# Starting the expert-input products during the top-k search: AHEAD raised to 8, first two peer_u chunks staged in expert_v, PSUM banks exchanged

A Trainium2 kernel in raw Bass, reviewed for correctness before it was run.

## The reference

~~~python
import math
import jax, jax.numpy as jnp
from jax import lax
import numpy as np
D_MODEL = 1024
BATCH = 1
SEQ = 256
DEPTH = 2
HEAD_DIM = 64
A_HEADS = D_MODEL // (2 * HEAD_DIM)
DILATED_BRANCHES = ((128, 1), (512, 4), (2048, 16))
DIFF_HALF = 64
DIFF_VDIM = 2 * DIFF_HALF
B_HEADS = D_MODEL // (2 * DIFF_VDIM)
C_HEADS = D_MODEL // HEAD_DIM
Q_BLOCK = 128
N_BUCKETS = 32
MAX_DISTANCE = 2048
BIAS_HEADS = A_HEADS + B_HEADS
PEER_HEADS = 8
N_KEYS = 128
N_EXPERTS = N_KEYS * N_KEYS
PEER_TOPK = 16
PEER_KEY_HALF = 128
PEER_CHUNK = 128
RMS_EPS = 1e-6
NEG_INF = -1e30
FORGET_BIAS_INIT = 3.0
A_WIDTH = A_HEADS * HEAD_DIM
B_QK_WIDTH = B_HEADS * 2 * DIFF_HALF
B_V_WIDTH = B_HEADS * DIFF_VDIM
EVEN_IN = 3 * A_WIDTH + 2 * B_QK_WIDTH + B_V_WIDTH
EVEN_MIX = A_WIDTH + B_V_WIDTH
C_WIDTH = C_HEADS * HEAD_DIM
ODD_IN = 3 * C_WIDTH + C_HEADS
kernel_name = 'hybrid_dilated_diff_fox_peer'
def rms_norm(x, g):
    x32 = x.astype(jnp.float32)
    y = x32 * lax.rsqrt(jnp.mean(x32 * x32, axis=-1, keepdims=True) + RMS_EPS)
    return (y * g.astype(jnp.float32)).astype(x.dtype)
def t5_bucket(dist):
    max_exact = N_BUCKETS // 2
    d = jnp.maximum(dist, 1).astype(jnp.float32)
    large = max_exact + (jnp.log(d / max_exact) / math.log(MAX_DISTANCE / max_exact)
                         * (N_BUCKETS - max_exact)).astype(jnp.int32)
    large = jnp.minimum(large, N_BUCKETS - 1)
    return jnp.where(dist < max_exact, dist, large)
def split_heads(t, n_heads):
    b, s, _ = t.shape
    return t.reshape(b, s, n_heads, -1).transpose(0, 2, 1, 3)
def sweep_query_blocks(fn, q):
    b, h, s, dq = q.shape
    nb = s // Q_BLOCK
    qb = q.reshape(b, h, nb, Q_BLOCK, dq).transpose(2, 0, 1, 3, 4)
    out = lax.map(lambda a: fn(a[0], a[1]), (jnp.arange(nb, dtype=jnp.int32), qb))
    out = out.transpose(1, 0, 3, 2, 4)
    return out.reshape(b, s, h * out.shape[-1])
def dilated_attention(q, k, v, bias_table):
    scale = HEAD_DIM ** -0.5
    branch_offs = [d * jnp.arange(w // d + 1, dtype=jnp.int32) for (w, d) in DILATED_BRANCHES]
    branch_bias = [bias_table[t5_bucket(o)].T for o in branch_offs]
    def block(bi, qblk):
        pos = bi * Q_BLOCK + jnp.arange(Q_BLOCK, dtype=jnp.int32)
        outs, lses = [], []
        for offs, bb in zip(branch_offs, branch_bias):
            idx = pos[:, None] - offs[None, :]
            valid = idx >= 0
            idx = jnp.maximum(idx, 0)
            kg = k[:, :, idx]
            vg = v[:, :, idx]
            logits = jnp.einsum('bhqd,bhqnd->bhqn', qblk, kg).astype(jnp.float32) * scale
            logits = jnp.where(valid, logits + bb[None, :, None, :].astype(jnp.float32), NEG_INF)
            lse = jax.nn.logsumexp(logits, axis=-1, keepdims=True)
            p = jnp.exp(logits - lse)
            outs.append(jnp.einsum('bhqn,bhqnd->bhqd', p.astype(v.dtype), vg).astype(jnp.float32))
            lses.append(lse)
        wts = jax.nn.softmax(jnp.stack(lses), axis=0)
        return jnp.sum(wts * jnp.stack(outs), axis=0).astype(v.dtype)
    return sweep_query_blocks(block, q)
def diff_attention(q, k, v, bias_table, lam, lam_init, ln_g):
    scale = DIFF_HALF ** -0.5
    s = q.shape[2]
    kpos = jnp.arange(s, dtype=jnp.int32)
    k1, k2 = k[..., :DIFF_HALF], k[..., DIFF_HALF:]
    def block(bi, qblk):
        qpos = bi * Q_BLOCK + jnp.arange(Q_BLOCK, dtype=jnp.int32)
        dist = qpos[:, None] - kpos[None, :]
        causal = dist >= 0
        bias = bias_table[t5_bucket(jnp.maximum(dist, 0))].transpose(2, 0, 1).astype(jnp.float32)
        def attn_map(qh, kh):
            l = jnp.einsum('bhqd,bhkd->bhqk', qh, kh).astype(jnp.float32) * scale + bias[None]
            return jax.nn.softmax(jnp.where(causal, l, NEG_INF), axis=-1)
        a = attn_map(qblk[..., :DIFF_HALF], k1) - lam * attn_map(qblk[..., DIFF_HALF:], k2)
        o = jnp.einsum('bhqk,bhkd->bhqd', a.astype(v.dtype), v)
        return (rms_norm(o, ln_g) * (1.0 - lam_init)).astype(v.dtype)
    return sweep_query_blocks(block, q)
def forgetting_attention(q, k, v, fg_logit):
    scale = HEAD_DIM ** -0.5
    s = q.shape[2]
    kpos = jnp.arange(s, dtype=jnp.int32)
    c = jnp.cumsum(jax.nn.log_sigmoid(fg_logit.astype(jnp.float32)), axis=-1)
    def block(bi, qblk):
        qpos = bi * Q_BLOCK + jnp.arange(Q_BLOCK, dtype=jnp.int32)
        causal = kpos[None, :] <= qpos[:, None]
        cq = lax.dynamic_slice_in_dim(c, bi * Q_BLOCK, Q_BLOCK, axis=2)
        l = jnp.einsum('bhqd,bhkd->bhqk', qblk, k).astype(jnp.float32) * scale
        l = l + cq[..., :, None] - c[..., None, :]
        p = jax.nn.softmax(jnp.where(causal, l, NEG_INF), axis=-1)
        return jnp.einsum('bhqk,bhkd->bhqd', p.astype(v.dtype), v)
    return sweep_query_blocks(block, q)
def even_mixer(h, w_in, w_out, rel_bias, lam_params, ln_g, layer):
    p = h @ w_in
    qa = split_heads(p[..., :A_WIDTH], A_HEADS)
    ka = split_heads(p[..., A_WIDTH:2 * A_WIDTH], A_HEADS)
    va = split_heads(p[..., 2 * A_WIDTH:3 * A_WIDTH], A_HEADS)
    off = 3 * A_WIDTH
    qb = split_heads(p[..., off:off + B_QK_WIDTH], B_HEADS)
    off = off + B_QK_WIDTH
    kb = split_heads(p[..., off:off + B_QK_WIDTH], B_HEADS)
    off = off + B_QK_WIDTH
    vb = split_heads(p[..., off:], B_HEADS)
    lam_init = 0.8 - 0.6 * math.exp(-0.3 * layer)
    lp = lam_params.astype(jnp.float32)
    lam = jnp.exp(jnp.sum(lp[0] * lp[1])) - jnp.exp(jnp.sum(lp[2] * lp[3])) + lam_init
    oa = dilated_attention(qa, ka, va, rel_bias[:, :A_HEADS])
    ob = diff_attention(qb, kb, vb, rel_bias[:, A_HEADS:], lam, lam_init, ln_g)
    return jnp.concatenate([oa, ob], axis=-1) @ w_out
def odd_mixer(h, w_in, b_f, w_out):
    p = h @ w_in
    q = split_heads(p[..., :C_WIDTH], C_HEADS)
    k = split_heads(p[..., C_WIDTH:2 * C_WIDTH], C_HEADS)
    v = split_heads(p[..., 2 * C_WIDTH:3 * C_WIDTH], C_HEADS)
    fg = (p[..., 3 * C_WIDTH:] + b_f).transpose(0, 2, 1)
    return forgetting_attention(q, k, v, fg) @ w_out
def peer_ffn(h, wq, subkeys, u, v):
    b, s, d = h.shape
    t = b * s
    ht = h.reshape(t, d)
    q = (ht @ wq).reshape(t, PEER_HEADS, 2, PEER_KEY_HALF)
    sc = jnp.einsum('thcd,hcnd->thcn', q, subkeys).astype(jnp.float32)
    top_s, top_i = lax.top_k(sc, PEER_TOPK)
    cand_s = (top_s[:, :, 0, :, None] + top_s[:, :, 1, None, :]).reshape(t, PEER_HEADS, -1)
    cand_i = (top_i[:, :, 0, :, None] * N_KEYS + top_i[:, :, 1, None, :]).reshape(t, PEER_HEADS, -1)
    best_s, best_j = lax.top_k(cand_s, PEER_TOPK)
    idx = jnp.take_along_axis(cand_i, best_j, axis=-1)
    gate = jax.nn.softmax(best_s, axis=-1)
    nc = t // PEER_CHUNK
    xs = (ht.reshape(nc, PEER_CHUNK, d),
          idx.reshape(nc, PEER_CHUNK, PEER_HEADS * PEER_TOPK),
          gate.reshape(nc, PEER_CHUNK, PEER_HEADS * PEER_TOPK).astype(h.dtype))
    def chunk(a):
        xc, ic, gc = a
        act = jax.nn.gelu(jnp.einsum('cd,ced->ce', xc, u[ic]), approximate=False)
        return jnp.einsum('ce,ced->cd', gc * act, v[ic])
    return lax.map(chunk, xs).reshape(b, s, d)
def setup_inputs(seed: int = 0) -> dict:
    key = jax.random.key(seed)
    ks = jax.random.split(key, 16)
    n_even = (DEPTH + 1) // 2
    n_odd = DEPTH // 2
    nrm = jax.random.normal
    f32 = jnp.float32
    return {
        'x': nrm(ks[0], (BATCH, SEQ, D_MODEL), f32),
        'norm_mix_g': 1.0 + 0.02 * nrm(ks[1], (DEPTH, D_MODEL), f32),
        'norm_ffn_g': 1.0 + 0.02 * nrm(ks[2], (DEPTH, D_MODEL), f32),
        'final_norm_g': 1.0 + 0.02 * nrm(ks[3], (D_MODEL,), f32),
        'rel_bias': 0.5 * nrm(ks[4], (N_BUCKETS, BIAS_HEADS), f32),
        'even_w_in': nrm(ks[5], (n_even, D_MODEL, EVEN_IN), f32) * D_MODEL ** -0.5,
        'even_w_out': nrm(ks[6], (n_even, EVEN_MIX, D_MODEL), f32) * EVEN_MIX ** -0.5,
        'diff_lambda': 0.1 * nrm(ks[7], (n_even, 4, DIFF_HALF), f32),
        'diff_ln_g': 1.0 + 0.02 * nrm(ks[8], (n_even, DIFF_VDIM), f32),
        'odd_w_in': nrm(ks[9], (n_odd, D_MODEL, ODD_IN), f32) * D_MODEL ** -0.5,
        'odd_b_f': FORGET_BIAS_INIT + 0.5 * nrm(ks[10], (n_odd, C_HEADS), f32),
        'odd_w_out': nrm(ks[11], (n_odd, C_WIDTH, D_MODEL), f32) * C_WIDTH ** -0.5,
        'peer_wq': nrm(ks[12], (DEPTH, D_MODEL, PEER_HEADS * 2 * PEER_KEY_HALF), f32) * D_MODEL ** -0.5,
        'peer_subkeys': nrm(ks[13], (DEPTH, PEER_HEADS, 2, N_KEYS, PEER_KEY_HALF), f32) * PEER_KEY_HALF ** -0.5,
        'peer_u': nrm(ks[14], (DEPTH, N_EXPERTS, D_MODEL), f32) * D_MODEL ** -0.5,
        'peer_v': nrm(ks[15], (DEPTH, N_EXPERTS, D_MODEL), f32) * PEER_HEADS ** -0.5,
    }
def reference(x, norm_mix_g, norm_ffn_g, final_norm_g, rel_bias, even_w_in, even_w_out,
              diff_lambda, diff_ln_g, odd_w_in, odd_b_f, odd_w_out, peer_wq, peer_subkeys,
              peer_u, peer_v):
    for layer in range(DEPTH):
        h = rms_norm(x, norm_mix_g[layer])
        i = layer // 2
        if layer % 2 == 0:
            x = x + even_mixer(h, even_w_in[i], even_w_out[i], rel_bias,
                               diff_lambda[i], diff_ln_g[i], layer)
        else:
            x = x + odd_mixer(h, odd_w_in[i], odd_b_f[i], odd_w_out[i])
        h = rms_norm(x, norm_ffn_g[layer])
        x = x + peer_ffn(h, peer_wq[layer], peer_subkeys[layer], peer_u[layer], peer_v[layer])
    return rms_norm(x, final_norm_g)
_drawn_inputs = setup_inputs
def setup_inputs(seed=0):
    import zlib
    import numpy as np
    out = dict(_drawn_inputs(seed))
    spreads = {}
    factors = {}
    for name, (base, spread) in spreads.items():
        noise = np.random.default_rng([zlib.crc32(name.encode()), seed]).standard_normal(out[name].shape)
        drawn = base * np.exp(spread * noise) if base else spread * noise
        out[name] = __import__('jax').numpy.asarray(drawn.astype(out[name].dtype))
    for name, factor in factors.items():
        out[name] = (out[name] * factor).astype(out[name].dtype)
    return out
~~~

## The kernel before

This version passed the check below.

Parts that the change does not touch are left out, as marked.

~~~python
import math
import numpy as np
import concourse.bass as bass
from concourse import mybir
from contextlib import ExitStack
P = 128
D = 1024
KT = D // P
SEQ = 256
TT = SEQ // P
LAYERS = 2
A_HEADS, B_HEADS, C_HEADS = 8, 4, 16
BIAS_HEADS = A_HEADS + B_HEADS
BUCKETS, MAX_DISTANCE = 32, 2048
BRANCHES = ((128, 1), (512, 4), (2048, 16))
HEAD = 64
SCALE = HEAD ** -0.5
UNITS = D // P
UW = 3 * P
HEADS, TOPK, NKEYS = 8, 16, 128
HALVES = 2 * HEADS
SUM_BLOCKS = ((0, 1, 16), (1, 3, 8), (4, 12, 4))
SUMS_AT = tuple(sum(r * w for _, r, w in SUM_BLOCKS[:j]) for j in range(len(SUM_BLOCKS) + 1))
SUMS = SUMS_AT[-1]
EPS = 1e-6
LAM_INIT = 0.8 - 0.6 * math.exp(-0.3 * 0)
MASKED = -1e30
LOWEST = -3.0e38
SPAN = SEQ + P - 1
TOK_GROUP = 4
HOT_SLOTS = 4
AHEAD = 6
TOK_BODY = TOK_GROUP * HOT_SLOTS
TOK_HALF = TOK_BODY // 2
F32 = mybir.dt.float32
F32R = mybir.dt.float32r
BF16 = mybir.dt.bfloat16
U32 = mybir.dt.uint32
ALU = mybir.AluOpType
ACT = mybir.ActivationFunctionType
AX_X = mybir.AxisListType.X
class NormSems:
    def __init__(self, sem):
        self.sq = sem("norm_sumsq")
        self.ms = sem("norm_meansq")
        self.root = sem("norm_root")
        self.hn = sem("norm_scaled")
        self.tr = sem("norm_transposed")
        self.hT = sem("norm_hT")
class ExpertSems:
    def __init__(self, sem):
# ... lines 52 to 54 left out
        self.wq_split = sem("wq_lo_ready")
        self.u_loaded = [sem("u%d_loaded" % b) for b in range(2)]
        self.v_loaded = [sem("v%d_loaded" % b) for b in range(2)]
        self.u_hi = sem("u_hi_ready")
        self.u_split = sem("u_lo_ready")
        self.v_hi = sem("v_hi_ready")
        self.v_split = sem("v_lo_ready")
# ... lines 62 to 110 left out
def build(nc, a):
    with ExitStack() as ctx:
        def sb(name, shape, dt=F32):
            return ctx.enter_context(nc.sbuf_tensor(name, shape, dt))
        def sem(name):
            return ctx.enter_context(nc.semaphore(name))
# ... lines 117 to 165 left out
        ps = ctx.enter_context(nc.psum_tensor("ps", [P, 8, 512], F32))
# ... lines 167 to 252 left out
        MIX, FFN, LAST = [0, 2], [1, 3], 2 * LAYERS
        norms = NormSems(sem)
        ex = ExpertSems(sem)
        L = [LayerSems(sem, "L%d_" % n) for n in range(LAYERS)]
        bias_row = nc.dram_tensor("bias_row", (BIAS_HEADS, SPAN), F32, kind="Internal").ap()
        cum_row = nc.dram_tensor("cum_row", (C_HEADS, SEQ), F32, kind="Internal").ap()
        bias_src = bass.AP(tensor=bias_row.tensor, offset=0, ap=[[1, P], [SPAN, BIAS_HEADS], [1, SEQ]])
        CONSTS = 4 + 2 * LAYERS
        FLIP_BANKS = (6, 7, 0, 1, 2, 3)
        def free(u):
            return u + 1
        def done(u):
            return u + 2
        def credit(eng, *sems):
            for x in sems:
                eng.sem_inc(x, 1)
        def over_pairs(eng, n, body, before_last=None):
            if n == 0:
                with eng.Fori(0, 2) as i:
                    body("B", i, False)
                body("A", 2, False)
                if before_last:
                    before_last()
                body("A", 3, True)
            else:
                with eng.Fori(0, 3) as i:
                    body("C", i, False)
                body("C", 3, True)
        def summed(tt):
            return ps[:, 2 * tt:2 * tt + 2, :].rearrange("p b c -> p (b c)")
        def tile_half(t, tt, half):
            return t[:, 4 * half:4 * half + 4, tt * P:(tt + 1) * P]
        block = ctx.enter_context(nc.Block())
        @block.sync
        def _(sp):
            for tt in range(TT):
                sp.dma_start(x[:, tt, :], a["x"][0, tt * P:(tt + 1) * P, :]).then_inc(s_x[tt], 16)
            sp.dma_start(row_in[0:BUCKETS, 0:SPAN], a["c_bucket"]).then_inc(s_row, 16)
            sp.dma_start(row_out[0:BUCKETS, 0:BIAS_HEADS], a["rel_bias"]).then_inc(s_row, 16)
            sp.dma_start(row_mask[0:BIAS_HEADS, 0:SPAN], a["c_rowmask"]).then_inc(s_row, 16)
            sp.dma_start(ident[:, :], a["c_ident"]).then_inc(s_const, 16)
            sp.dma_start(flip, a["c_flip"]).then_inc(s_const, 16)
            for n in range(LAYERS):
                sp.dma_start(gains[:, 2 * n, :], a["mix_g"][n]).then_inc(s_const, 16)
                sp.dma_start(gains[:, 2 * n + 1, :], a["ffn_g"][n]).then_inc(s_const, 16)
            sp.dma_start(lam_in[:, :], a["diff_lambda"].partition_broadcast(P)).then_inc(s_const, 16)
            sp.dma_start(ln_g, a["diff_ln_g"].partition_broadcast(P)).then_inc(s_const, 16)
            for n in range(LAYERS):
                s = L[n]
# ... lines 302 to 304 left out
                if n > 0:
                    sp.wait_ge(ex.product, n * NKEYS)
                load_unit(0)
                if n == 0:
# ... lines 309 to 316 left out
                else:
                    sp.dma_start(tri, a["c_tri"]).then_inc(s_fgw, 16)
                    sp.dma_start(mask8, a["c_mask8"]).then_inc(s_fgw, 16)
                    load_unit(1)
                    sp.wait_ge(s_cumrow, 1)
                    sp.dma_start(cum_row, cumT_row[0:C_HEADS, :]).then_inc(s_cumst, 16)
                    sp.wait_ge(s_cumst, 16)
                    sp.dma_start(cumT8, cum_row.rearrange("h t -> (h t)").partition_broadcast(P)
                                 .rearrange("p (h t) -> p h t", h=C_HEADS)).then_inc(s_cumld, 16)
                with sp.Fori(1, UNITS // 2) as i:
                    for b in range(2):
                        sp.wait_ge(s.v_projected, 2 * i + b - 1)
                        sp.dma_start(w_unit[:, b, :, 2 * P:], a["w_value"][n, 2 * i + b])\
                          .then_inc(s.w_loaded[b], 16)
                        sp.wait_ge(ex.unit_split, n * UNITS + 2 * i + b - 1)
                        sp.dma_start(w_unit[:, b, :, 0:2 * P], a["w_qk"][n, 2 * i + b])\
                          .then_inc(s.w_loaded[b], 16)
                sp.dma_start(w_out, a["w_out"][n]).then_inc(s.wo_loaded, 16)
                sp.wait_ge(s.qk_projected, UNITS)
                for c in range(2):
                    sp.dma_start(expert_u[:, c], a["w_query"][n, c]).then_inc(s.wq_loaded[c], 16)
                sp.wait_ge(s.x_mid, TT)
                sp.dma_start(subkeys, a["subkeys"][n]).then_inc(s.sk_loaded, 16)
                with sp.Fori(1, HEADS) as i:
                    for c in range(2):
                        sp.wait_ge(ex.wq_split, n * HALVES + 2 * (i - 1) + c + 1)
                        sp.dma_start(expert_u[:, c], a["w_query"][n, 2 * i + c]).then_inc(s.wq_loaded[c], 16)
                for b in range(2):
                    sp.wait_ge(ex.wq_split, (n + 1) * HALVES - 1 + b)
                    sp.dma_start(expert_u[:, b], a["peer_u"][n, b]).then_inc(ex.u_loaded[b], 16)
                    sp.dma_start(expert_v[:, b, :], a["peer_v"][n][:, b, :]).then_inc(ex.v_loaded[b], 16)
                def reload_u(i, b):
                    sp.wait_ge(ex.u_split, n * NKEYS + 2 * (i - 1) + b + 1)
                    sp.dma_start(expert_u[:, b], a["peer_u"][n, 2 * i + b]).then_inc(ex.u_loaded[b], 16)
                def reload_v(i, b):
                    sp.wait_ge(ex.v_split, n * NKEYS + 2 * (i - 1) + b + 1)
                    sp.dma_start(expert_v[:, b, :], a["peer_v"][n][:, 2 * i + b, :]).then_inc(ex.v_loaded[b], 16)
                with sp.Fori(1, AHEAD // 2 + 1) as i:
                    for b in range(2):
                        reload_u(i, b)
                with sp.Fori(1, AHEAD // 2 + 1) as i:
                    for b in range(2):
                        reload_v(i, b)
                with sp.Fori(AHEAD // 2 + 1, NKEYS // 2) as i:
                    for b in range(2):
                        reload_u(i, b)
                        reload_v(i, b)
            sp.wait_ge(ex.v_split, LAYERS * NKEYS)
            sp.dma_start(expert_v[:, 0, :], a["final_g"].partition_broadcast(P)).then_inc(s_fgain, 16)
            for tt in range(TT):
                sp.wait_ge(s_y, tt + 1)
                sp.dma_start(a["y"][0, tt * P:(tt + 1) * P, :], h[:, tt, :]).then_inc(s_out, 16)
            sp.wait_ge(s_out, 16 * TT)
        @block.tensor
        def _(pe):
            def turn(src, tt, bank, done):
                for kt in range(KT):
                    c = (kt % 4) * P
                    last = pe.transpose(ps[:, bank + 2 * tt + kt // 4, c:c + P], src[:, tt, kt * P:(kt + 1) * P],
                                        ident[:, :])
                    if kt % 4 == 3:
                        last.then_inc(done, 1)
            def project_unit(s, n, b, u, i, between=None):
                pe.wait_ge(s.w_loaded[b], 32 * (i + 1))
                pe.wait_ge(s.v_copied, free(u))
                for tt in range(TT):
                    for kt in range(KT):
# ... lines 384 to 386 left out
                if between:
                    between()
                pe.wait_ge(s.qk_copied, free(u))
                pe.wait_ge(ex.unit_hi, n * UNITS + u + 1)
                pe.wait_ge(ex.hT_split, 2 * TT * (MIX[n] + 1))
# ... lines 392 to 403 left out
            def attend(s, kind, b, u):
                pe.wait_ge(s.qk_copied, done(u))
                for m in range(2):
                    r = slice(m * HEAD, (m + 1) * HEAD)
                    pe.wait_ge(s.pt_copied[m], free(u))
                    pe.matmul(ps[:, 6 + m, 0:P], qkT[r, b, 0:P], qkT[r, b, SEQ:SEQ + P], start=True, stop=True)
                    pe.matmul(ps[:, 6 + m, P:3 * P], qkT[r, b, P:SEQ], qkT[r, b, SEQ:2 * SEQ],
                              start=True, stop=True).then_inc(s.scores[m], 1)
            def combine(s, kind, b, u):
                for m in range(2):
# ... lines 414 to 418 left out
                pe.wait_ge(s.v_copied, done(u))
                pe.wait_ge(s.o_normed, free(u))
                w = P if kind == "B" else HEAD
                for m in range(2):
# ... lines 423 to 434 left out
            pe.matmul(ps[0:BIAS_HEADS, 5, 0:SPAN], row_out[0:BUCKETS, 0:BIAS_HEADS], row_in[0:BUCKETS, 0:SPAN],
                      start=True, stop=True).then_inc(s_rowmm, 1)
            pe.wait_ge(s_const, 16 * CONSTS)
            for n in range(LAYERS):
# ... lines 439 to 467 left out
                if n == 0:
                    pe.wait_ge(s_bias, 16)
                    for j, bank in enumerate(FLIP_BANKS):
                        pe.matmul(ps[:, bank, :], flip, hankel[:, 2 * j:2 * j + 2, :].rearrange("p h k -> p (h k)"),
                                  start=True, stop=True).then_inc(s_flip, 1)
                    pe.wait_ge(s_flipped, 2)
                def pair(kind, i, last_pair):
# ... lines 475 to 481 left out
                def mix(tt, half):
# ... lines 483 to 486 left out
                    last.then_inc(s.mixed, 1)
                pe.wait_ge(s.o_normed, free(UNITS))
                for tt in range(TT):
                    turn(o_rows, tt, 0, s.o_tr)
# ... lines 491 to 504 left out
                with pe.Fori(0, HEADS) as i:
                    for c in range(2):
                        pe.wait_ge(ex.wq_hi, n * HALVES + 2 * i + c + 1)
                        pe.wait_ge(s.q_copied[c], free(i))
                        for kt in range(KT):
                            for t in (hT_hi, hT_lo):
# ... lines 511 to 513 left out
                        for kt in range(KT):
                            last = pe.matmul(ps[:, 4 + c, 0:SEQ], u_lo[:, c, kt, :], hT_hi[:, kt, :],
                                             start=False, stop=(kt == KT - 1))
                        last.then_inc(s.q_ready[c], 1)
                    for c in range(2):
                        pe.wait_ge(s.q_copied[c], done(i))
                        if c == 0:
                            pe.wait_ge(s.sc_read, free(i))
                        for tt in range(TT):
                            last = pe.matmul(ps[:, 6 + c, tt * P:(tt + 1) * P], qTs[:, c, tt * P:(tt + 1) * P],
                                             subkeys[:, 2 * i + c, :], start=True, stop=True)
                        last.then_inc(s.sc_ready[c], 1)
                for tt in range(TT):
                    for half in range(2):
                        last = pe.matmul(ps[:, 2 * tt + half, :], ident[:, :], x[:, tt, half * 512:(half + 1) * 512],
                                         start=True, stop=False)
                last.then_inc(ex.seeded, 1)
                first = n * NKEYS
                def experts_in(b, c, bank):
                    pe.wait_ge(ex.u_hi, c + 1)
                    for kt in range(KT):
                        for t in (hT_hi, hT_lo):
                            pe.matmul(ps[:, bank, 0:SEQ], u_hi[:, b, kt, :], t[:, kt, :],
                                      start=(kt == 0 and t is hT_hi), stop=False)
                    pe.wait_ge(ex.u_split, c + 1)
                    for kt in range(KT):
                        last = pe.matmul(ps[:, bank, 0:SEQ], u_lo[:, b, kt, :], hT_hi[:, kt, :],
                                         start=False, stop=(kt == KT - 1))
                    last.then_inc(ex.act_ready, 1)
                pe.wait_ge(s.sc_read, free(HEADS))
                for b in range(2):
                    experts_in(b, first + b, 6 + b)
                with pe.Fori(1, AHEAD // 2) as i:
                    for b in range(2):
                        pe.wait_ge(ex.gelu, first + 2 * i + b - 1)
                        experts_in(b, first + 2 * i + b, 6 + b)
                for w in range(3):
                    pe.wait_ge(s.picked, 1 + w // 2)
                    for tt in range(TT):
                        c = w * SEQ + tt * P
                        last = pe.transpose(ps[:, 4 + c // 512, c % 512:c % 512 + P], picks[:, w, tt, :], ident[:, :])
                    if w > 0:
                        last.then_inc(s.picks_tr, 1)
                pe.wait_ge(ex.gelu, first + AHEAD)
                with pe.Fori(0, SEQ // TOK_BODY) as i:
                    for g in range(HOT_SLOTS):
                        if g % 2 == 0:
                            pe.wait_ge(s.gate_copied[g // 2], free(i))
                        pe.wait_ge(s.gated, HOT_SLOTS * i + g + 1)
                        for j in range(TOK_GROUP):
                            last = pe.matmul(ps[:, 4 + g, j * P:(j + 1) * P], onehots[g][:, 0, j, :],
                                             onehots[g][:, 1, j, :], start=True, stop=True)
                        last.then_inc(s.gate_mm, 1)
                pe.wait_ge(s.gate_copied[0], free(SEQ // TOK_BODY))
                def experts_out(b, c, stop):
                    pe.wait_ge(ex.v_split, c + 1)
                    pe.wait_ge(ex.weighed, c + 1)
                    for tt in range(TT):
                        for w, v in ((weight_hi, v_hi), (weight_hi, v_lo), (weight_lo, v_hi)):
                            for half in range(2):
                                last = pe.matmul(ps[:, 2 * tt + half, :], w[:, b, tt * P:(tt + 1) * P],
                                                 v[:, b, half * 512:(half + 1) * 512], start=False,
                                                 stop=(stop and w is weight_lo))
                        if stop and tt == 0:
                            last.then_inc(ex.ended, 1)
                    last.then_inc(ex.summed, 1)
                experts_in(0, first + AHEAD, 4)
                with pe.Fori(0, AHEAD // 2) as i:
                    for b in range(2):
                        experts_out(b, first + 2 * i + b, False)
                with pe.Fori(AHEAD // 2, NKEYS // 2 - 1) as i:
                    c = first + 2 * i
                    experts_in(1, c + 1, 5)
                    experts_out(0, c, False)
                    experts_in(0, c + 2, 4)
# ... lines 589 to 594 left out
        def _(act):
            for s in L:
                credit(act, s.qk_copied, s.v_copied, *s.probs, *s.q_copied, *s.gate_copied)
            def norm(k, tt, src, junk, ready, ready_at):
                act.wait_ge(ready, ready_at)
                act.activation(junk[:, tt, :], src, ACT.Square, accum_out=sumsq[:, tt:tt + 1]).then_inc(norms.sq, 1)
                act.wait_ge(norms.ms, TT * k + tt + 1)
                act.activation(rstd[:, tt:tt + 1], sumsq[:, tt:tt + 1], ACT.Sqrt).then_inc(norms.root, 1)
            def round_hT(k, tt):
                for half in range(2):
                    act.wait_ge(norms.hT, 2 * TT * k + 2 * tt + half + 1)
                    act.copy(tile_half(hT_hi, tt, half), tile_half(hT, tt, half)).then_inc(ex.hT_hi, 1)
            def norm_sum(n):
                for tt, (ready, ready_at) in enumerate(((ex.ended, n), (ex.summed, n * NKEYS))):
                    norm(MIX[n] if n < LAYERS else LAST, tt, summed(tt), h, ready, ready_at)
            for n in range(LAYERS):
# ... lines 611 to 614 left out
                else:
# ... lines 616 to 619 left out
                    last.then_inc(ex.x_end, 1)
                def round_unit(b, u, turn):
                    act.wait_ge(s.w_loaded[b], 32 * (turn + 1))
                    for part in range(2):
                        last = act.copy(unit_hi[b][:, part], w_unit[:, b, :, part * P:(part + 1) * P])
# ... lines 625 to 637 left out
                def copy_unit(b, u):
# ... lines 639 to 641 left out
                    act.wait_ge(s.qk_projected, u + 1)
                    act.copy(qkT[:, b, :], ps[:, 4, :]).then_inc(s.qk_copied, 1)
                def pair(kind, i, last_pair):
                    for b in range(2):
                        u = 2 * i + b
                        for m in range(2):
                            act.wait_ge(s.max_ready[m], u + 1)
                            act.wait_ge(s.pt[m], free(u))
                            act.wait_ge(s.o_normed, free(u))
                            act.activation(probs[:, m, 0:P], logits[:, m, 0:P], ACT.Exp,
                                           bias=neg_max[:, m, 0:1], scale=-1.0, accum_out=denom[:, m, 0:1])
# ... lines 653 to 665 left out
                def round_wq(c, i):
                    act.wait_ge(s.wq_loaded[c], 16 * (i + 1))
                    act.copy(u_hi[:, c], expert_u[:, c]).then_inc(ex.wq_hi, 1)
                def copy_query(c, i):
                    act.wait_ge(s.q_ready[c], i + 1)
                    act.wait_ge(s.sc_ready[c], free(i))
                    act.copy(qTs[:, c, :], ps[:, 4 + c, 0:SEQ]).then_inc(s.q_copied[c], 1)
                for c in range(2):
                    round_wq(c, 0)
                for tt in range(TT):
                    norm(FFN[n], tt, x[:, tt, :], h_mid, s.x_mid, tt + 1)
                    round_hT(FFN[n], tt)
                with act.Fori(0, HEADS - 1) as i:
                    for c in range(2):
                        copy_query(c, i)
                        round_wq(c, i + 1)
                for c in range(2):
                    copy_query(c, HEADS - 1)
                def round_u(b, c, turn):
                    act.wait_ge(ex.u_loaded[b], 16 * (turn + 1))
                    act.copy(u_hi[:, b], expert_u[:, b]).then_inc(ex.u_hi, 1)
                def round_v(b, c, turn):
                    act.wait_ge(ex.v_loaded[b], 16 * (turn + 1))
                    act.copy(v_hi[:, b, :], expert_v[:, b, :]).then_inc(ex.v_hi, 1)
                first, turn0 = n * NKEYS, n * NKEYS // 2
                round_u(0, first, turn0)
                round_u(1, first + 1, turn0)
                act.wait_ge(s.gate_d, 1)
                act.activation(best_v, best_v, ACT.Exp).then_inc(s.gate_e, 1)
                def activate_ahead(b, k, i):
                    act.wait_ge(ex.act_ready, first + k + 1)
                    act.activation(acts_ahead[:, bass.ds(k, 1), :].rearrange("p o t -> p (o t)"),
                                   ps[:, 6 + b, 0:SEQ], ACT.Gelu).then_inc(ex.gelu, 1)
                    round_u(b, first + k + 2, turn0 + i + 1)
                for b in range(2):
                    activate_ahead(b, b, 0)
                with act.Fori(1, AHEAD // 2) as i:
                    for b in range(2):
                        activate_ahead(b, 2 * i + b, i)
                act.wait_ge(ex.seeded, n + 1)
                round_v(0, first, turn0)
                act.wait_ge(s.picks_tr, 1)
                act.copy(picksT[:, 0:2, :].rearrange("p w t -> p (w t)"), ps[:, 4, :]).then_inc(s.picksT, 1)
                act.wait_ge(s.picks_tr, 2)
                act.copy(picksT[:, 2, :], ps[:, 5, 0:SEQ]).then_inc(s.picksT, 1)
                with act.Fori(0, SEQ // TOK_BODY) as i:
                    for g in range(2):
                        act.wait_ge(s.gate_mm, HOT_SLOTS * i + 2 * (g + 1) + HOT_SLOTS)
                        act.copy(gate[:, :, bass.ds(TOK_BODY * i + TOK_HALF * g, TOK_HALF)],
                                 ps[:, 4 + 2 * g:6 + 2 * g, :].rearrange("p b (t i) -> p i (b t)", t=4))\
                           .then_inc(s.gate_copied[g], 1)
                def activate(b, c):
                    act.wait_ge(ex.act_ready, c + 1)
                    act.activation(gelu_act[:, b, :], ps[:, 4 + b, 0:SEQ], ACT.Gelu).then_inc(ex.gelu, 1)
                round_v(1, first + 1, turn0)
                activate(0, first + AHEAD)
                with act.Fori(0, AHEAD // 2) as i:
                    for b in range(2):
                        c = first + 2 * i + b + 1
                        act.wait_ge(ex.summed, c)
                        round_v(b, c + 1, turn0 + i + 1)
                round_u(0, first + AHEAD + 2, turn0 + AHEAD // 2 + 1)
                with act.Fori(AHEAD // 2, NKEYS // 2 - 2) as i:
                    c = first + 2 * i + 1
                    for b in (1, 0):
                        activate(b, c)
                        round_u(b, c + 2, turn0 + i + 1 + (1 - b))
                        act.wait_ge(ex.summed, c)
                        round_v(1 - b, c + 1, turn0 + i + 1)
                        c = c + 1
                c = first + NKEYS - 3
                activate(1, c)
                round_u(1, c + 2, turn0 + NKEYS // 2 - 1)
                act.wait_ge(ex.summed, c)
                round_v(0, c + 1, turn0 + NKEYS // 2 - 1)
# ... lines 741 to 746 left out
        def _(dve):
# ... lines 748 to 764 left out
            def norm_root(k, tt):
# ... lines 766 to 769 left out
                then(dve.reciprocal(rstd[:, tt:tt + 1], rstd[:, tt:tt + 1]))
            def norm_scale(k, tt, src, dst):
                norm_root(k, tt)
                dve.tensor_scalar(dst[:, tt, :], src, rstd[:, tt:tt + 1], None, ALU.mult).then_inc(norms.hn, 1)
            def norm_turned(k, tt, bank):
                for half in range(2):
# ... lines 776 to 780 left out
            def rest_hT(k, tt):
                for half in range(2):
                    dve.wait_ge(ex.hT_hi, 2 * TT * k + 2 * tt + half + 1)
                    dve.tensor_tensor(tile_half(hT_lo, tt, half), tile_half(hT, tt, half),
                                      tile_half(hT_hi, tt, half).bitcast(F32), ALU.subtract).then_inc(ex.hT_split, 1)
            for s in L:
                credit(dve, *s.pt_copied, s.o_normed, s.sc_read)
# ... lines 788 to 799 left out
            for n in range(LAYERS):
# ... lines 801 to 817 left out
                else:
# ... lines 819 to 826 left out
                    dve.wait_ge(act_straight, 1)
                    dve.tensor_scalar(lse_tmp[:, :, :], lse_tmp[:, :, :], 1.0, None, ALU.add).then_inc(s_fgneg, 1)
                    dve.wait_ge(s_fgln, 1)
                    dve.tensor_tensor(logsig[:, :, :], logsig[:, :, :], lse_tmp[:, :, :], ALU.subtract)\
# ... lines 831 to 838 left out
                def pair(kind, i, last_pair):
# ... lines 840 to 842 left out
                    for b in range(2):
                        u = 2 * i + b
                        for m in range(2):
# ... lines 846 to 859 left out
                            dve.wait_ge(s.scores[m], u + 1)
                            wait_apart(s.probs[m], free(u))
                            dve.tensor_tensor_reduce(logits[:, m, 0:P], ps[:, 6 + m, 0:P], t0, -SCALE, -LOWEST,
                                                     ALU.add, ALU.min, neg_max[:, m, 0:1])
# ... lines 864 to 893 left out
                def diff_norm():
                    dve.wait_ge(s.o_normed, free(UNITS - 2))
                    ob = o_rows.rearrange("p t (u c) -> p t u c", u=UNITS)
                    for tt in range(TT):
# ... lines 898 to 935 left out
                def search(st, i):
# ... lines 937 to 945 left out
                    for j in lanes:
                        st.wait(k1[j])
                        k2[j] = st.add(dve.match_replace(left[:, j[1], j[0], :], top[j][:, 0:8], src[j], LOWEST))
                        ins = dve.max_index(idx[j][:, 0:8], top[j][:, 0:8], src[j])
                    ins.then_inc(s.sc_read, 1)
                    for j in lanes:
                        st.wait(k2[j])
# ... lines 953 to 984 left out
                with dve.Fori(0, HEADS // 2) as i:
# ... lines 986 to 988 left out
                    assert st.n == 2 * per, st.n
                dve.wait_ge(s.topk_step, HEADS * per)
                bv = best_v.rearrange("p t h k -> p (t h) k")
                bj = best_j.rearrange("p t h k -> p (t h) k")
# ... lines 993 to 1030 left out
                dve.tensor_tensor(gate_out, bv, gate_z.unsqueeze(2).to_broadcast([P, groups, TOPK]),
                                  ALU.mult).then_inc(s.picked, 1)
                def rest_u(b, c):
                    dve.wait_ge(ex.u_hi, c + 1)
                    dve.tensor_tensor(u_lo[:, b], expert_u[:, b], u_hi[:, b].bitcast(F32),
                                      ALU.subtract).then_inc(ex.u_split, 1)
                def rest_v(b, c):
                    dve.wait_ge(ex.v_hi, c + 1)
                    dve.tensor_tensor(v_lo[:, b, :], expert_v[:, b, :], v_hi[:, b, :].bitcast(F32),
                                      ALU.subtract).then_inc(ex.v_split, 1)
                first = n * NKEYS
                dve.wait_ge(s.picksT, 1)
                dve.wait_ge(ex.seeded, n + 1)
                with dve.Fori(0, SEQ // TOK_BODY) as i:
# ... lines 1045 to 1054 left out
                for g in range(2):
                    dve.wait_ge(s.gate_copied[g], free(SEQ // TOK_BODY))
                def weigh(b, c, key, act):
                    dve.wait_ge(ex.gelu, c + 1)
                    dve.tensor_tensor(weight[:, b, :], act, gate[:, key, :], ALU.mult).then_inc(ex.product, 1)
                    dve.wait_ge(ex.product, c + 1)
                    dve.tensor_copy(weight_hi[:, b, :], weight[:, b, :]).then_inc(ex.product_hi, 1)
                    dve.wait_ge(ex.product_hi, c + 1)
                    dve.tensor_tensor(weight_lo[:, b, :], weight[:, b, :], weight_hi[:, b, :].bitcast(F32),
                                      ALU.subtract).then_inc(ex.weighed, 1)
                for b in range(2):
                    weigh(b, first + b, b, acts_ahead[:, b, :])
# ... lines 1067 to 1069 left out
                with dve.Fori(1, AHEAD // 2) as i:
                    for b in range(2):
# ... lines 1072 to 1074 left out
                        rest_v(b, c)
                dve.wait_ge(ex.summed, first + AHEAD - 1)
                weigh(0, first + AHEAD, AHEAD, gelu_act[:, 0, :])
                rest_v(0, first + AHEAD)
                rest_u(0, first + AHEAD + 2)
                rest_v(1, first + AHEAD + 1)
                with dve.Fori(AHEAD // 2, NKEYS // 2 - 2) as i:
                    for b, k in ((1, 1), (0, 2)):
# ... lines 1083 to 1085 left out
                        rest_v(1 - b, c + 1)
                c = first + NKEYS - 3
                weigh(1, c, NKEYS - 3, gelu_act[:, 1, :])
                rest_u(1, c + 2)
                rest_v(0, c + 1)
                weigh(0, c + 1, NKEYS - 2, gelu_act[:, 0, :])
                rest_v(1, c + 2)
                weigh(1, c + 2, NKEYS - 1, gelu_act[:, 1, :])
            dve.wait_ge(s_fgain, 16)
            for tt in range(TT):
                norm_root(LAST, tt)
                dve.scalar_tensor_tensor(h[:, tt, :], summed(tt), rstd[:, tt:tt + 1], expert_v[:, 0, :],
                                         ALU.mult, ALU.mult).then_inc(s_y, 1)
        @block.gpsimd
        def _(pool):
            for n in range(LAYERS):
                s = L[n]
                with pool.Fori(0, UNITS // 2) as i:
                    for b in range(2):
                        pool.wait_ge(ex.unit_hi, n * UNITS + 2 * i + b + 1)
                        for part in range(2):
                            last = pool.tensor_tensor(unit_lo[b][:, part], w_unit[:, b, :, part * P:(part + 1) * P],
                                                      unit_hi[b][:, part].bitcast(F32), ALU.subtract)
                        last.then_inc(ex.unit_split, 1)
                with pool.Fori(0, HEADS) as i:
                    for b in range(2):
                        pool.wait_ge(ex.wq_hi, n * HALVES + 2 * i + b + 1)
                        pool.tensor_tensor(u_lo[:, b], expert_u[:, b], u_hi[:, b].bitcast(F32),
                                           ALU.subtract).then_inc(ex.wq_split, 1)
                with pool.Fori(0, AHEAD // 2) as i:
                    for b in range(2):
                        pool.wait_ge(ex.u_hi, n * NKEYS + 2 * i + b + 1)
                        pool.tensor_tensor(u_lo[:, b], expert_u[:, b], u_hi[:, b].bitcast(F32),
                                           ALU.subtract).then_inc(ex.u_split, 1)
                pool.wait_ge(s.picksT, 2)
                with pool.Fori(0, SEQ // TOK_BODY) as i:
                    for g in range(HOT_SLOTS):
                        pool.wait_ge(s.hot, HOT_SLOTS * i + g + 1)
                        t = TOK_BODY * i + TOK_GROUP * g
                        pool.tensor_tensor(onehots[g][:, 0, :, :], onehots[g][:, 0, :, :],
                                           picksT[:, 2, bass.ds(t, TOK_GROUP)].unsqueeze(2)
                                           .to_broadcast([P, TOK_GROUP, P]), ALU.mult).then_inc(s.gated, 1)
def _t5_bucket(dist):
    exact = BUCKETS // 2
    d = np.maximum(dist, 1).astype(np.float32)
    large = exact + (np.log(d / np.float32(exact)).astype(np.float32) / np.float32(math.log(MAX_DISTANCE / exact))
                     * np.float32(BUCKETS - exact)).astype(np.int32)
    return np.where(dist < exact, dist, np.minimum(large, BUCKETS - 1))
def _constants():
    dist = SEQ - 1 - np.arange(SPAN)
    bucket = _t5_bucket(np.maximum(dist, 0))
    onehot = (np.arange(BUCKETS)[:, None] == bucket[None, :]).astype(np.float32)
    mult = sum(((dist % d == 0) & (dist <= w)).astype(np.float64) for w, d in BRANCHES)
    row_a = np.where((dist >= 0) & (mult > 0), np.log(np.maximum(mult, 1)), MASKED)
    row_b = np.where(dist >= 0, 0.0, MASKED)
    rowmask = np.stack([row_a] * A_HEADS + [row_b] * B_HEADS).astype(np.float32)
    p, k = np.arange(P)[:, None], np.arange(SEQ)[None, :]
    mask8 = np.where(P + p - k >= 0, 0.0, MASKED / SCALE).astype(np.float32)
    tri = np.stack([(p + P * t <= k) for t in range(TT)], 1).astype(np.float32)
    iota = np.broadcast_to(np.arange(P, dtype=np.float32), (P, P)).copy()
    return {"c_bucket": onehot, "c_rowmask": rowmask, "c_mask8": mask8, "c_tri": tri, "c_iota": iota,
            "c_ident": np.eye(P, dtype=np.float32), "c_flip": np.eye(P, dtype=np.float32)[::-1]}
def _layout(v):
# ... lines 1149 to 1178 left out
def kernel(**inputs):
# ... lines 1180 to 1185 left out
    for name, arr in data.items():
        arrays["in_" + name] = np.ascontiguousarray(arr)
        aps[name] = nc.dram_tensor("in_" + name, arr.shape, F32, kind="ExternalInput").ap()
    aps["y"] = nc.dram_tensor("out_y", (1, SEQ, D), F32, kind="ExternalOutput").ap()
# ... lines 1190 to 1193 left out
~~~

## The change

The change starts the PEER input products while the vector engine is still searching top-k, and raises the number of chunks computed ahead from six to eight. The first two `peer_u` chunks are loaded early into the still idle `expert_v` slots, so they need not wait for the query weights to leave `expert_u`. The early products move to PSUM banks 4 and 5, which the query projection has released, and the transposed picks move to banks 6 and 7 behind the scores. The rounding and subtraction steps on the scalar and GpSimd engines are reordered to match.

~~~diff
--- before.py
+++ after.py
@@ -28,9 +28,9 @@
 LOWEST = -3.0e38
 SPAN = SEQ + P - 1
 TOK_GROUP = 4
 HOT_SLOTS = 4
-AHEAD = 6
+AHEAD = 8
 TOK_BODY = TOK_GROUP * HOT_SLOTS
 TOK_HALF = TOK_BODY // 2
 F32 = mybir.dt.float32
 F32R = mybir.dt.float32r
@@ -279,8 +279,10 @@
                     body("C", i, False)
                 body("C", 3, True)
         def summed(tt):
             return ps[:, 2 * tt:2 * tt + 2, :].rearrange("p b c -> p (b c)")
+        def first_u(b):
+            return expert_v[:, b, :].rearrange("p (k c) -> p k c", k=KT)
         def tile_half(t, tt, half):
             return t[:, 4 * half:4 * half + 4, tt * P:(tt + 1) * P]
         block = ctx.enter_context(nc.Block())
         @block.sync
@@ -334,25 +336,29 @@
                 sp.dma_start(w_out, a["w_out"][n]).then_inc(s.wo_loaded, 16)
                 sp.wait_ge(s.qk_projected, UNITS)
                 for c in range(2):
                     sp.dma_start(expert_u[:, c], a["w_query"][n, c]).then_inc(s.wq_loaded[c], 16)
+                for b in range(2):
+                    sp.dma_start(first_u(b), a["peer_u"][n, b]).then_inc(ex.u_loaded[b], 16)
                 sp.wait_ge(s.x_mid, TT)
                 sp.dma_start(subkeys, a["subkeys"][n]).then_inc(s.sk_loaded, 16)
                 with sp.Fori(1, HEADS) as i:
                     for c in range(2):
                         sp.wait_ge(ex.wq_split, n * HALVES + 2 * (i - 1) + c + 1)
                         sp.dma_start(expert_u[:, c], a["w_query"][n, 2 * i + c]).then_inc(s.wq_loaded[c], 16)
                 for b in range(2):
                     sp.wait_ge(ex.wq_split, (n + 1) * HALVES - 1 + b)
-                    sp.dma_start(expert_u[:, b], a["peer_u"][n, b]).then_inc(ex.u_loaded[b], 16)
+                    sp.dma_start(expert_u[:, b], a["peer_u"][n, 2 + b]).then_inc(ex.u_loaded[b], 16)
+                for b in range(2):
+                    sp.wait_ge(ex.u_split, n * NKEYS + b + 1)
                     sp.dma_start(expert_v[:, b, :], a["peer_v"][n][:, b, :]).then_inc(ex.v_loaded[b], 16)
                 def reload_u(i, b):
                     sp.wait_ge(ex.u_split, n * NKEYS + 2 * (i - 1) + b + 1)
                     sp.dma_start(expert_u[:, b], a["peer_u"][n, 2 * i + b]).then_inc(ex.u_loaded[b], 16)
                 def reload_v(i, b):
                     sp.wait_ge(ex.v_split, n * NKEYS + 2 * (i - 1) + b + 1)
                     sp.dma_start(expert_v[:, b, :], a["peer_v"][n][:, 2 * i + b, :]).then_inc(ex.v_loaded[b], 16)
-                with sp.Fori(1, AHEAD // 2 + 1) as i:
+                with sp.Fori(2, AHEAD // 2 + 1) as i:
                     for b in range(2):
                         reload_u(i, b)
                 with sp.Fori(1, AHEAD // 2 + 1) as i:
                     for b in range(2):
@@ -539,23 +545,25 @@
                     for kt in range(KT):
                         last = pe.matmul(ps[:, bank, 0:SEQ], u_lo[:, b, kt, :], hT_hi[:, kt, :],
                                          start=False, stop=(kt == KT - 1))
                     last.then_inc(ex.act_ready, 1)
+                for b in range(2):
+                    pe.wait_ge(s.q_copied[b], free(HEADS))
+                    experts_in(b, first + b, 4 + b)
+                with pe.Fori(1, AHEAD // 2) as i:
+                    for b in range(2):
+                        pe.wait_ge(ex.gelu, first + 2 * i + b - 1)
+                        experts_in(b, first + 2 * i + b, 4 + b)
                 pe.wait_ge(s.sc_read, free(HEADS))
-                for b in range(2):
-                    experts_in(b, first + b, 6 + b)
-                with pe.Fori(1, AHEAD // 2) as i:
-                    for b in range(2):
-                        pe.wait_ge(ex.gelu, first + 2 * i + b - 1)
-                        experts_in(b, first + 2 * i + b, 6 + b)
                 for w in range(3):
                     pe.wait_ge(s.picked, 1 + w // 2)
                     for tt in range(TT):
                         c = w * SEQ + tt * P
-                        last = pe.transpose(ps[:, 4 + c // 512, c % 512:c % 512 + P], picks[:, w, tt, :], ident[:, :])
+                        last = pe.transpose(ps[:, 6 + c // 512, c % 512:c % 512 + P], picks[:, w, tt, :], ident[:, :])
                     if w > 0:
                         last.then_inc(s.picks_tr, 1)
                 pe.wait_ge(ex.gelu, first + AHEAD)
+                pe.wait_ge(s.picksT, 2)
                 with pe.Fori(0, SEQ // TOK_BODY) as i:
                     for g in range(HOT_SLOTS):
                         if g % 2 == 0:
                             pe.wait_ge(s.gate_copied[g // 2], free(i))
@@ -680,35 +688,36 @@
                         copy_query(c, i)
                         round_wq(c, i + 1)
                 for c in range(2):
                     copy_query(c, HEADS - 1)
-                def round_u(b, c, turn):
+                def round_u(b, c, turn, src=None):
                     act.wait_ge(ex.u_loaded[b], 16 * (turn + 1))
-                    act.copy(u_hi[:, b], expert_u[:, b]).then_inc(ex.u_hi, 1)
+                    act.copy(u_hi[:, b], src or expert_u[:, b]).then_inc(ex.u_hi, 1)
                 def round_v(b, c, turn):
                     act.wait_ge(ex.v_loaded[b], 16 * (turn + 1))
                     act.copy(v_hi[:, b, :], expert_v[:, b, :]).then_inc(ex.v_hi, 1)
                 first, turn0 = n * NKEYS, n * NKEYS // 2
-                round_u(0, first, turn0)
-                round_u(1, first + 1, turn0)
+                for b in range(2):
+                    round_u(b, first + b, turn0, first_u(b))
+                def activate_ahead(b, k, i, more=True):
+                    act.wait_ge(ex.act_ready, first + k + 1)
+                    if more:
+                        round_u(b, first + k + 2, turn0 + i + 1)
+                    act.activation(acts_ahead[:, k, :], ps[:, 4 + b, 0:SEQ], ACT.Gelu).then_inc(ex.gelu, 1)
+                for b in range(2):
+                    activate_ahead(b, b, 0)
                 act.wait_ge(s.gate_d, 1)
                 act.activation(best_v, best_v, ACT.Exp).then_inc(s.gate_e, 1)
-                def activate_ahead(b, k, i):
-                    act.wait_ge(ex.act_ready, first + k + 1)
-                    act.activation(acts_ahead[:, bass.ds(k, 1), :].rearrange("p o t -> p (o t)"),
-                                   ps[:, 6 + b, 0:SEQ], ACT.Gelu).then_inc(ex.gelu, 1)
-                    round_u(b, first + k + 2, turn0 + i + 1)
-                for b in range(2):
-                    activate_ahead(b, b, 0)
-                with act.Fori(1, AHEAD // 2) as i:
-                    for b in range(2):
-                        activate_ahead(b, 2 * i + b, i)
+                for k in range(2, AHEAD):
+                    activate_ahead(k % 2, k, k // 2, more=(k < AHEAD - 2))
+                act.wait_ge(s.picks_tr, 1)
+                act.copy(picksT[:, 0:2, :].rearrange("p w t -> p (w t)"), ps[:, 6, :]).then_inc(s.picksT, 1)
+                act.wait_ge(s.picks_tr, 2)
+                act.copy(picksT[:, 2, :], ps[:, 7, 0:SEQ]).then_inc(s.picksT, 1)
                 act.wait_ge(ex.seeded, n + 1)
                 round_v(0, first, turn0)
-                act.wait_ge(s.picks_tr, 1)
-                act.copy(picksT[:, 0:2, :].rearrange("p w t -> p (w t)"), ps[:, 4, :]).then_inc(s.picksT, 1)
-                act.wait_ge(s.picks_tr, 2)
-                act.copy(picksT[:, 2, :], ps[:, 5, 0:SEQ]).then_inc(s.picksT, 1)
+                for b in range(2):
+                    round_u(b, first + AHEAD + b, turn0 + AHEAD // 2)
                 with act.Fori(0, SEQ // TOK_BODY) as i:
                     for g in range(2):
                         act.wait_ge(s.gate_mm, HOT_SLOTS * i + 2 * (g + 1) + HOT_SLOTS)
                         act.copy(gate[:, :, bass.ds(TOK_BODY * i + TOK_HALF * g, TOK_HALF)],
@@ -1111,13 +1120,16 @@
                     for b in range(2):
                         pool.wait_ge(ex.wq_hi, n * HALVES + 2 * i + b + 1)
                         pool.tensor_tensor(u_lo[:, b], expert_u[:, b], u_hi[:, b].bitcast(F32),
                                            ALU.subtract).then_inc(ex.wq_split, 1)
-                with pool.Fori(0, AHEAD // 2) as i:
-                    for b in range(2):
-                        pool.wait_ge(ex.u_hi, n * NKEYS + 2 * i + b + 1)
-                        pool.tensor_tensor(u_lo[:, b], expert_u[:, b], u_hi[:, b].bitcast(F32),
-                                           ALU.subtract).then_inc(ex.u_split, 1)
+                def rest_u(b, c, src):
+                    pool.wait_ge(ex.u_hi, c + 1)
+                    pool.tensor_tensor(u_lo[:, b], src, u_hi[:, b].bitcast(F32), ALU.subtract).then_inc(ex.u_split, 1)
+                for b in range(2):
+                    rest_u(b, n * NKEYS + b, first_u(b))
+                with pool.Fori(1, AHEAD // 2) as i:
+                    for b in range(2):
+                        rest_u(b, n * NKEYS + 2 * i + b, expert_u[:, b])
                 pool.wait_ge(s.picksT, 2)
                 with pool.Fori(0, SEQ // TOK_BODY) as i:
                     for g in range(HOT_SLOTS):
                         pool.wait_ge(s.hot, HOT_SLOTS * i + g + 1)
~~~

## The check

The check is the build for the chip, then a run in the instruction-level simulator with its race detector on. The run must end, and the outputs must be finite and agree with the reference within bounds. The ways it can end:

A. it passes
B. a data race: two accesses to the same memory (SBUF, PSUM or DRAM) that nothing orders, a PSUM bank conflict among them
C. a semaphore race: a wait that different increments can meet, or an increment or clear that is not ordered with a wait and can change what the wait sees
D. deadlock or hang: instructions wait on each other for ever, whether the build finds the cycle, the simulator stops, or the run times out
E. NaN or inf turns up in an output or on the way
F. wrong values: finite, but they differ from the reference by more than the check allows
G. a read of memory that was never written or still holds another tile's data, or an access out of bounds
H. the build refuses the kernel: no space, an operand or instruction that the hardware rules do not allow, or a check of the builder such as low-precision accumulation
I. the chip stops the program with an error

## The review, before the run

**PSUM banks.** The early `experts_in(b, first + b, 4 + b)` follows `pe.wait_ge(s.q_copied[b], free(HEADS))`. That is 9, one credit plus eight copies, so the last query has been read. Later chunks wait for `ex.gelu` of the chunk two before, so each bank is read before it is rewritten. The pick transposes write banks 6 and 7 after `s.sc_read` reaches 9. The gate products use banks 4 to 7, behind `ex.gelu >= first + AHEAD` and the new `s.picksT >= 2`. Safe.

**u_hi and u_lo.** `round_u(b, first + k + 2, ...)` follows `ex.act_ready >= first + k + 1`. By then PE has read chunk k, and it had itself waited for `ex.u_split`. For chunks 0 and 1, `copy_query(c, HEADS - 1)` waits for `q_ready`, so the query weights are finished with. The pool follows `ex.u_hi`. Safe.

**Counts, AHEAD = 8.**
- Each `u_loaded[b]` receives 1 + 1 + 3 + 59 = 64 loads per layer, which matches `turn0 = n * 64`.
- `u_hi` reaches chunks 2 to 7 in `activate_ahead`, then 8 and 9 through `round_u(b, first + AHEAD + b, turn0 + AHEAD // 2)`. The total is AHEAD + 2, as before.
- The pool splits chunks 0 to 7. The visible vector tail is written in terms of AHEAD.

**Deadlock.** The v0 load waits for `u_split >= 1`, which needs only the early u0 load, the act copy and the pool. Act stops at `gate_d` after two activations, and the visible code shows no need of PE or act in the search before that. Chunks 8 and 9 need `u_split >= 7 + b`, which the pool reaches alone. No cycle found.

**expert_v as staging.** In layer 1, `qk_projected` follows the last `v_split` of layer 0 through `summed` and the norm. The first v loads wait for `u_split >= n * NKEYS + b + 1`, after both act and pool have read `first_u(b)`. The allocation lines are not shown. If a view such as `h_mid` lies over `expert_v`, the earlier load would be a data race. The same doubt covers `acts_ahead`, now written before `gate_d` and 2 KiB larger.

**Shapes.** `first_u(b)` is [P, 8, 128], matching `u_hi[:, b]`. `src or expert_u[:, b]` depends on an access pattern being truthy, which is likely.

**u_loaded: least trust.** Previously every second DMA on `u_loaded[b]` was issued behind `u_split` of the previous chunk, hence after act had seen the previous load finish. Now two loads share the semaphore with no such link:
- `sp.dma_start(first_u(b), a["peer_u"][n, b]).then_inc(ex.u_loaded[b], 16)`
- `sp.dma_start(expert_u[:, b], a["peer_u"][n, 2 + b]).then_inc(ex.u_loaded[b], 16)`

Between them SP waits for `x_mid` and `wq_split`, and neither depends on the first load having landed. The only consumer is `act.wait_ge(ex.u_loaded[b], 16 * (turn + 1))` in `round_u`, which act reaches after its last `round_wq`. SP needs only `wq_split` 15 or 16, so it can issue the second load before act has waited for the first.

In layer 0 the wait for 16 can therefore be met by increments of either DMA, or a mixture. The usual timing hides this, but no ordering edge does. The Trainium skill's page "DMA: Bandwidth & Descriptors" says DMAs on one queue do not complete in FIFO order, and that two in flight on one semaphore can satisfy a wait early; it asks for one semaphore per in-flight slot.

The rest of the visible code keeps that rule: `s_x[tt]` is separate for each tile, and `w_loaded[b]` is waited on only for both halves at 32. A detector that works on ordering should object here, unless it treats one DMA queue as FIFO.

**Numerics.** The same products in the same precision. Nothing new.

Chances: A 24%, B 15%, C 48%, D 3%, E 1%, F 3%, G 1%, H 4%, I 1%.

Forecast: C

## The result

The version passed the check.

## Which parts matter

Each of these was run through the same check:

- the change without its part at lines 338 to 346 (from `sp.wait_ge(s.x_mid, TT)`) of the kernel before: failed with a data race ("RaceCondition: Single-core race (core 0) / READ(expert_v) without proper synchronization with prior op WRITE(expert_v) that updates v0_loaded to 16, but this READ only waited on v0_loaded >= 0. The prior op is SDMA packets on HWDGE queue of SP (qSPDynamicHW) engines 0,1,2,3,4,5,6,7,8,9,10,11,12,13,14,15 (#53 on engine 0). / Prior Instruction I-163 :  SP DMACopy out=[dt.float32@expert_v_set:[[2048, 128], [1, 1024]]] in=[dt.float32@in_peer_v_set:[[131072, 128], [1, 1024]]] queue=qSPDynamicHW mode=Copy oob_is_err=True cce_op=AluOpType.bypass single_packet=F")
- the change without its part at lines 691 to 1119 (from `round_u(0, first, turn0)`) of the kernel before: failed with a data race ("RaceCondition: Single-core race (core 0) / READ(expert_u) without proper synchronization with prior op WRITE(expert_u) that updates u0_loaded to 32, but this READ only waited on u0_loaded >= 16. The prior op is SDMA packets on HWDGE queue of SP (qSPDynamicHW) engines 0,1,2,3,4,5,6,7,8,9,10,11,12,13,14,15 (#54 on engine 0). / Prior Instruction I-164 :  SP DMACopy wait:S[wq_lo_ready]>=15 out=[dt.float32@expert_u_set:[[2048, 128], [1, 1024]]] in=[dt.float32@in_peer_u_set+262144:[[1024, 128], [1, 1024]]] queue=qSPDynamicHW mode=Copy oob_is_err=True cce_op=Al")

## Why

The version passed the build, the run and the race detector. The risks sit where loads share a semaphore, where `expert_v` serves twice, and where PSUM banks changed hands.

**Two loads on `u_loaded[b]`.** Act waits for 16 before chunk b. The staging load `sp.dma_start(first_u(b), a["peer_u"][n, b])` and the chunk 2 + b load both raise that semaphore. If both were in flight, 16 could be a mixture. The code gives this chain against that:

- After the staging loads, SP issues the remaining `w_query` loads on the same queue.
- Act waits for them in `round_wq`: `act.wait_ge(s.wq_loaded[c], 16 * (i + 1))`. At i = 7 this is 128, every increment of the layer's eight loads on that semaphore.
- The copy raises `wq_hi`, the pool then raises `wq_split`, and SP waits for 15 + b (layer 0) before loading chunk 2 + b.

The Trainium skill, "DMA: Bandwidth & Descriptors", says a semaphore increment lands only after every earlier write from the same DMA engine. If the `w_query` loads use the same 16 engines, a full count on them means the staging loads and their increments have landed before chunk 2 + b is issued. So 16 can only mean the staging load. The `w_query` source layout is not printed, but its destination has 128 partitions.

The tool texts are consistent with this. The second run attributes 32 on `u0_loaded` to the load at `in_peer_u_set+262144`, which is chunk 2 (2 × 131072). Whether the detector uses this chain or simply treats a queue as ordered is not shown. Issuing chunk 2 + b without that `wq_split` wait could overwrite query weights still in use; the earlier `wq_split` waits in the `w_query` loop would still carry the chain (not run).

**`expert_v` as staging.** Act copies `first_u(b)` and the pool subtracts from it. Only then does `sp.wait_ge(ex.u_split, n * NKEYS + b + 1)` let the `peer_v` load go. Without the SP part, the run failed with `READ(expert_v)` against the `peer_v` write, having "only waited on v0_loaded >= 0". That write is #53, and chunk 2 in the other run is #54. Restoring the old order puts `peer_v` one place after the `peer_u` load, so #53 fits only if the two staging loads were gone too. The run therefore does not isolate the `u_split` wait.

**Readers must follow the loads.** Without the act and pool part, chunk 0 was read from `expert_u` after a wait for 16, while chunk 2's load, which raises 32, wrote there. The `first_u(b)` source in both engines is what makes the early load usable. The pass also clears `src or expert_u[:, b]`.

**Reload counts.** `sp.Fori(2, AHEAD // 2 + 1)` loads chunks 4 to 9, each after `u_split` of the chunk two before. Starting at 1 would load chunks 2 and 3 twice and shift every later count (not run).

**PSUM.** Banks 4 and 5 are free after `pe.wait_ge(s.q_copied[b], free(HEADS))`, nine with the credit. Banks 6 and 7 are free after `sc_read`. The new `pe.wait_ge(s.picksT, 2)` repeats an order already there: `gated` comes from the pool after its own `pool.wait_ge(s.picksT, 2)`. Dropping it was not run.

**No cycle.** Act stops at `gate_d` after two activations. The search it waits for uses scores that PE issued before the expert products. The pass confirms that nothing in the omitted lines closes a loop.

## On a chip

The pass does not show that a chip keeps the two `u_loaded[b]` loads apart. That rests on the strongly ordered semaphore write described in the Trainium skill's page "DMA: Bandwidth & Descriptors", and on the `w_query` loads using all 16 engines, which the printed code does not establish. No chip run is shown, and neither is any timing for the earlier start.

## The review in hindsight

The forecast was C and the kernel passed. The step that went wrong is "Between them SP waits for `x_mid` and `wq_split`, and neither depends on the first load having landed."

The review took `wq_split` to speak only for the query weights. All but the first pair of the `w_query` loads it stands for are issued behind the staging load on the same queue, and act waits for their full counts. The page the review cited also says that an increment lands only after all earlier writes of its engine. Following `wq_split` back through `wq_hi`, `wq_loaded` and the order of SP's loads would have shown that edge before any run, provided that the loads use the same engines.

The page's warning concerns two loads in flight together, and on that chain these two are not. "The usual timing hides this, but no ordering edge does" repeats the same unchecked claim.

The rest held: the banks, the counts, the reuse of `expert_v` and the absence of a cycle were worked out correctly. The doubt about hidden overlays was fair, given the lines left out, and the pass closes it for this check.

## What to carry to other kernels

When two loads share a semaphore, ask whether the second can be issued before the first has landed. Trace every wait in front of the second back to its source, including waits on other loads issued later on the same queue and engines. When a buffer is borrowed for staging, its real load must wait for the last staging reader, and every reader of the staged chunk must move to the staged copy in the same change; both runs with a part left out, in which loads and readers no longer matched, failed with a data race.
